# A change to a kernel

A Trainium2 kernel in Tile. Each change is traced through the code before it is run; then its result is given, and at the end why.

## The inputs

From the reference program:

~~~python
D_MODEL = 1024
BATCH = 1
SEQ = 512
DEPTH = 2
DEC_BATCH = 8
DEC_SEQ = 4
PAST_LEN = 4096
PAGE_SIZE = 128
N_MIXERS = 2
N_SSD_LAYERS = (DEPTH + 1) // 2
N_HGRN_LAYERS = DEPTH // 2
SSD_EXPAND = 2
SSD_D_INNER = SSD_EXPAND * D_MODEL
SSD_HEAD_DIM = 64
SSD_N_HEADS = SSD_D_INNER // SSD_HEAD_DIM
SSD_N_GROUPS = 4
SSD_HEADS_PER_GROUP = SSD_N_HEADS // SSD_N_GROUPS
SSD_D_STATE = 128
SSD_CONV_W = 4
SSD_GN = SSD_N_GROUPS * SSD_D_STATE
SSD_CONV_DIM = SSD_D_INNER + 2 * SSD_GN
SSD_IN_DIM = SSD_D_INNER + SSD_CONV_DIM + SSD_N_HEADS
SSD_CHUNK = 64
HGRN_EXPAND = 128
HGRN_N_HEADS = D_MODEL // HGRN_EXPAND
HGRN_DK = HGRN_EXPAND
HGRN_DV = D_MODEL // HGRN_N_HEADS
HGRN_F = HGRN_N_HEADS * HGRN_DK
HGRN_IN_DIM = 2 * HGRN_F + 2 * D_MODEL
HGRN_CHUNK = 32
LB_FLOOR = 1e-20
D_FF = 4 * D_MODEL
EPS = 1e-5
kernel_name = 'hybrid_ssd_hgrn2_decoder_step'
~~~

The reference program's inputs, by name, type and shape:

~~~text
x_prompt: float32 [1, 512, 1024]
x_sample: float32 [8, 4, 1024]
state_ssd_conv: float32 [1, 8, 3, 3072]
state_ssd_ssm: float32 [1, 8, 32, 64, 128]
state_hgrn: float32 [1, 8, 8, 128, 128]
norm_mix_w: float32 [2, 1024]
norm_mlp_w: float32 [2, 1024]
norm_f_w: float32 [1024]
ssd_w_in: float32 [1, 1024, 5152]
ssd_conv_w: float32 [1, 4, 3072]
ssd_conv_b: float32 [1, 3072]
ssd_dt_bias: float32 [1, 32]
ssd_a_log: float32 [1, 32]
ssd_d: float32 [1, 32]
ssd_norm_w: float32 [1, 2048]
ssd_w_out: float32 [1, 2048, 1024]
hgrn_w_in: float32 [1, 1024, 4096]
hgrn_lb_raw: float32 [1, 1024]
hgrn_norm_w: float32 [1, 1024]
hgrn_w_out: float32 [1, 1024, 1024]
mlp_w_up: float32 [2, 1024, 4096]
mlp_w_down: float32 [2, 4096, 1024]
~~~

## The kernel

This version passes the check below. Parts that the changes do not touch are left out, as marked.

~~~python
import dataclasses
from contextlib import ExitStack
import numpy as np
import concourse.bass as bass
import concourse.tile as tile
from concourse import mybir
from concourse._compat import with_exitstack
F32 = mybir.dt.float32
F32R = mybir.dt.float32r
I32 = mybir.dt.int32
AF = mybir.ActivationFunctionType
ALU = mybir.AluOpType
ADD, SUB, MUL, MAX, MIN = ALU.add, ALU.subtract, ALU.mult, ALU.max, ALU.min
P = 128
D = 1024
KT = D // P
NP_ = 512
NS = 32
T = NP_ + NS
HF = T // 2
SEQS = 8
# ... lines 22 to 27 left out
        for _ in range(n):
# ... lines 29 to 32 left out
ORDER = _order("4z0 6i0 6i1 4z1 3i2 o0 i2 o0 i2 o0 i2 o0 2i3 o1 i3 o1 i3 o1 i3 o1 i3 4z2 4z3 4o2 4o3")
# ... lines 34 to 38 left out
U_MLP = U_SSD_OUT + 16
# ... lines 40 to 43 left out
SLOTS = (("p1", 0), ("p2", 1), ("n6", 3), ("q7", 4), ("n5", 6), ("p3", 9), ("q4", 12))
MLP_GROUPS = 4
# ... lines 46 to 81 left out
V_LB = 200
N_VEC = 208
@with_exitstack
def trunk(ctx: ExitStack, tc: tile.TileContext, io):
# ... lines 86 to 89 left out
    wraw = ctx.enter_context(tc.tile_pool(name="wraw", bufs=3))
    wcv = ctx.enter_context(tc.tile_pool(name="wcv", bufs=4))
    psb = ctx.enter_context(tc.tile_pool(name="psb", bufs=2, space=PS))
# ... lines 93 to 102 left out
    nc.scalar.dma_start(vec, io["vec"])
    first = [wraw.tile([P, 1024], F32, tag="raw", name=f"raw{i}") for i in range(2)]
    for u, c, k in ((0, 0, 0), (0, 512, 1), (1, 0, 2), (1, 512, 4), (None, 0, 6)):
        if u is not None:
            nc.sync.dma_start(first[u][:, c : c + 512], io["W"][u][:, c : c + 512])
        k1 = k + 1 if k < 2 else k + 2
        nc.sync.dma_start(xa[:, k:k1], io["xT"][:, k:k1])
    ssq = const.tile([P, T], F32, name="ssq")
    nc.gpsimd.memset(ssq, 0.0)
    nt = ctx.enter_context(tc.tile_pool(name="nt", bufs=2))
    cold = psm.tile([P, 512], F32, tag="mx", name="cold")
    for _ in range(3):
        nc.tensor.matmul(cold, ssq[:, :P], ssq[:, :512], start=True, stop=True)
    ready = {}
    loaded = {("u", i): t for i, t in enumerate(first)}
    state = {"load": 2, "conv": 0}
    loads = [("u", u) for u in range(U_MLP)]
    jobs = [(("u", u), u) for u in range(U_MLP)]
    def plan_mlp(ub, last):
        plan = _mlp_plan(ub, last)
        for x in plan:
            if x[0] in "ud":
                if x[0] == "u" or x[2] == 0:
                    loads.append(("u", x[1]))
                    jobs.append((("u", x[1]), len(loads) - 1))
            else:
                if x[0] == "p1":
                    loads.extend([("v", x[1]), ("u", x[1])])
                if x[0] == "q4":
                    loads.append(("a22", x[1]))
                jobs.append((x, len(loads) - 1))
        return plan
    by_load = {ub + i for ub in (U_MLP, U_MLP2) for i in (1, 2, 3, 4, 5, 6, 8, 9)}
    by_load |= set(range(U_HGRN_OUT, U_HGRN_OUT + 4))
    plans = [plan_mlp(U_MLP, False)]
    hgrn_pairs, hgrn_forms = _hgrn_plan(U_HGRN_IN)
    pair_at = {u: i for i, u in enumerate(hgrn_pairs)}
    for i in range(4 * H_WHOLE):
        loads.append(("u", U_HGRN_IN + i))
# ... lines 142 to 151 stand in the diff
    for u in range(U_HGRN_OUT, U_MLP2):
        loads.append(("u", u))
        jobs.append((("u", u), len(loads) - 1))
    plans.append(plan_mlp(U_MLP2, True))
    place = {key: i for i, (key, _) in enumerate(jobs)}
    mp = {}
    sp = {}
    def load_next():
        kind, u = loads[state["load"]]
        state["load"] += 1
        if kind == "u":
            raw = wraw.tile([P, 1024], F32, tag="raw", name=f"raw{u}")
            nc.sync.dma_start(raw, io["W"][u])
        elif kind == "c":
            raw = wraw.tile([P, 1024], F32, tag="raw", name=f"raw{u}").bitcast(F32R)
            nc.gpsimd.dma_start(raw, io["W"][u])
# ... lines 168 to 173 stand in the diff
                nc.gpsimd.dma_start(loaded["v", u][:, c : c + 512], io["W"][u + 1][:, :512], accum_op=ADD)
        else:
            raw = mp["w"].tile([P, 1024], F32, tag="v", bufs=2, name=f"v{u}")
            nc.sync.dma_start(raw[:, :512], io["W"][u + 1][:, 512:])
            nc.sync.dma_start(raw[:, 512:], io["W"][u][:, :512])
            if u not in pair_at:
                for c in (0, 512):
                    nc.gpsimd.dma_start(raw[:, c : c + 512], io["W"][u + 1][:, :512], accum_op=ADD)
        loaded[kind, u] = raw
    load_next()
    nc.scalar.dma_start(ident, io["ident"])
    def pinned(ins):
        tc.keep_in_program_order(ins)
    def split(raw, hi, lo, eng=None):
        nc.scalar.copy(hi, raw)
        (eng or nc.vector).tensor_tensor(lo, raw, hi.bitcast(F32), SUB)
    def conv_unit():
        if state["conv"] >= len(jobs):
            return
        (kind, u), at = jobs[state["conv"]]
        state["conv"] += 1
        with tc.high_priority() if u > 2 else ExitStack():
            while state["load"] <= min(at + (1 if "h" in mp and u >= U_HGRN_OUT else 3 if mp else 2 if "w" in sp else 1), len(loads) - 1):
                kind_, u_ = loads[state["load"]]
                if kind_ not in "uc" and (not mp or (u_ in pair_at) != ("h" in mp)):
                    break
                load_next()
        with tc.high_priority() if u > 2 and not mp else ExitStack():
            if kind == "u":
                raw = loaded.pop(("u", u))
                hi = halves("whi", u)
                lo = lows.pop(u) if added(u) else halves("wlo", u)
                for a in range(2 if mp and u in by_load else 0):
                    nc.scalar.activation(lo[a], raw[:, 512 * a : 512 * a + 512], AF.Copy, scale=-1.0)
                    nc.gpsimd.dma_start(lo[a], io["W"][u][:, 512 * a : 512 * a + 512], accum_op=ADD)
                for a in range(2):
                    c = raw[:, 512 * a : 512 * a + 512]
                    if added(u) or mp and u in by_load:
                        nc.scalar.copy(hi[a], c)
# ... lines 213 to 218 left out
            elif u in pair_at:
                hi, lo = pair_form(kind, u)
            else:
                hi, lo = form(kind, u)
        ready[kind, u] = (hi, lo)
# ... lines 224 to 228 left out
    def added_low(u):
        raw = loaded["u", u]
        lo = sp["w"].tile([P, 1024], F32R, tag="wlo", bufs=1, name=f"wlo{u}")
        nc.scalar.activation(lo, raw, AF.Copy, scale=-1.0)
        lows[u] = [lo[:, :512], lo[:, 512:]]
        for a in range(2):
            nc.gpsimd.dma_start(lows[u][a], io["W"][u][:, 512 * a : 512 * a + 512], accum_op=ADD)
    def low_ahead(u):
        while ("c", u) not in loaded:
            load_next()
        hi = loaded["c", u]
        lo = mp["w"].tile([P, 1024], F32R, tag="lo12", bufs=2, name=f"lo{u}")
        nc.scalar.activation(lo, hi.bitcast(F32), AF.Copy, scale=-1.0)
        nc.gpsimd.dma_start(lo, io["W"][u], accum_op=ADD)
        lows[u] = lo
    def pair_form(name, u):
        if name in ("p1", "p2"):
            return None, None
        v = loaded["v", u]
        if name == "n6":
# ... lines 249 to 261 stand in the diff
        v = loaded.get(("v", u))
        if name == "n6":
            s2 = mp["w"].tile([P, 512], F32, tag="s2", bufs=1, name=f"s2_{u}")
            nc.vector.tensor_tensor(s2, v[:, :512], a1[:, :512], ADD)
            loaded["s2", u] = s2
        if name == "q7":
            s2 = loaded["s2", u]
            nc.vector.tensor_tensor(s2, s2, a1[:, 512:], ADD)
        raw = {
            "p1": lambda: a1[:, :512], "p2": lambda: a1[:, 512:], "n6": lambda: s2, "q7": lambda: v[:, 512:],
            "n5": lambda: v[:, :512], "p3": lambda: loaded["s2", u], "q4": lambda: loaded["a22", u],
        }[name]()
        hi = wcv.tile([P, 512], F32R, tag="whi", name=f"fh{u}_{name}")
        lo = wcv.tile([P, 512], F32R, tag="wlo", name=f"fl{u}_{name}")
        split(raw, hi, lo)
        return [hi], [lo]
    def halves_of(job):
        (kind, u), _ = job
        return 2 if kind == "u" else 0 if u in pair_at and kind in ("p1", "p2") else 1
# ... lines 281 to 288 stand in the diff
    def take(key):
        i = place[key]
        if mp:
            ahead()
            while state["conv"] <= i:
                state["live"] += halves_of(jobs[state["conv"]])
                conv_unit()
        else:
            while state["conv"] <= min(i + 1, len(jobs) - 1) and jobs[state["conv"]][0][0] == "u":
                conv_unit()
# ... lines 299 to 301 left out
    queues = [[], [], []]
    def tick():
        for q in queues:
            if q:
                q[0][1] -= 1
                while q and q[0][1] <= 0:
                    step(q)
    def step(q):
        try:
            q[0][1] += next(q[0][0])
        except StopIteration:
            left = q.pop(0)[1]
            if q:
                q[0][1] += left
    def background(gen, name, after=None, q=0, wait=1.0):
        i = len(queues[q])
        if after is not None:
            i = max([k + 1 for k, e in enumerate(queues[q]) if e[2] == after], default=0)
        queues[q].insert(i, [gen, wait if i == 0 else 0.0, name])
    def drain(name):
        for q in queues:
            while any(e[2] == name for e in q):
                step(q)
    def block(w, c):
        return w[c // 512][:, c % 512 : c % 512 + P]
    def products(ps, w, ops, first, last, c0=0, step=P, run=0, every=6):
# ... lines 328 to 332 left out
        for i, (k, j) in enumerate(order):
            oh, ol = ops[k]
            a, o = ((w[0], oh), (w[0], ol), (w[1], oh))[j]
            for h in range(2):
                nc.tensor.matmul(
                    ps[:, h, :HF], block(a, c0 + k * step), o[:, h * HF : (h + 1) * HF],
# ... lines 339 to 343 left out
        return psb.tile([P, 2, 512], F32, tag="acc", name=name)
# ... lines 345 to 348 left out
    def newton(ms, n, at=None):
        p = ms.shape[0]
        if at is None:
            r, t, m = (nt.tile([P, n], F32, tag=f"nw{c}", name=f"nw{c}")[:p] for c in "rtm")
        else:
            r, t, m = at
        nc.vector.tensor_scalar(r.bitcast(I32), ms.bitcast(I32), -0.5, 1597463007.0, MUL, ADD)
        nc.vector.tensor_scalar(m, ms, -0.5, None, MUL)
        for _ in range(3):
# ... lines 358 to 361 left out
    def column_sums(ps, parts, n):
        for i, t in enumerate(parts):
            for j in range(4):
                nc.tensor.matmul(
                    ps[32 * j : 32 * j + 32, :n], ones[:, 0:1].to_broadcast([P, 32]), t[:, j * n : (j + 1) * n],
                    start=(i == 0), stop=(i == len(parts) - 1), tile_position=(0, 32 * j),
                )
    def spread(pss, r, n):
        for e in range(2):
            for a in range(2):
                rows = slice(64 * a, 64 * a + 64)
                c = 64 * a + 32 * e
                nc.tensor.matmul(
                    pss[a][:, e * n : (e + 1) * n], ident[rows, c : c + 1].to_broadcast([64, P]), r[rows],
                    start=True, stop=True, tile_position=(64 * a, 0),
                )
    def rstd_steps(scale, name, res, where, wait):
        n = T // 4
        pc = mx(f"{name}_pc")
        column_sums(pc, [ssq], n)
        rb = where.tile([P, T], F32, tag="rb", bufs=1, name=f"{name}_rb")
        r, t, m, ms = (rb[:, i * n : (i + 1) * n] for i in range(4))
        nc.vector.tensor_scalar(ms, pc[:, :n], scale, EPS, MUL, ADD)
        newton(ms, n, (r, t, m))
        yield wait
        pr = [mx(f"{name}_pr{a}") for a in range(2)]
        spread(pr, r, n)
        for a in range(2):
            nc.scalar.copy(rb[:, a * HF : (a + 1) * HF], pr[a][:, :HF])
        res.append(rb)
    def scaled_split(t, col, hi, lo):
        nc.scalar.activation(hi, t, AF.Copy, scale=col)
        nc.vector.scalar_tensor_tensor(lo, t, col, hi.bitcast(F32), MUL, SUB)
    def add_squares(t, first, name):
        if first:
            nc.scalar.activation(ssq[:, :T], t, AF.Square)
        else:
            sq = nt.tile([P, 571], F32, tag="t", name=name)[:, :T]
            nc.scalar.activation(sq, t, AF.Square)
# ... lines 401 to 414 left out
    def last_norm(k):
        nc.scalar.activation(weighted(k), x[k], AF.Copy, scale=vec[:, V_NF + k : V_NF + k + 1])
# ... lines 417 to 422 left out
    def ssd(then):
        es = ExitStack()
        cp = es.enter_context(tc.tile_pool(name="s_const", bufs=1, reuse_waits="tile"))
        pool = es.enter_context(tc.tile_pool(name="s_pool", bufs=1, reuse_waits="tile"))
        p2 = es.enter_context(tc.tile_pool(name="s_p2", bufs=2, reuse_waits="tile"))
        sp["w"] = pool
        wdt = pool.tile([P, KT, NS], F32, tag="bt", name="wdt")
        nc.scalar.dma_start(wdt, io["w_dt"])
        cmask = cp.tile([P, P], F32, name="cmask")
        nc.sync.dma_start(cmask, io["cmask"])
        smask = cp.tile([NS, NS], F32, name="smask")
        nc.sync.dma_start(smask, io["smask"])
        cm = cp.tile([P, SEQS * NS + NS], F32, name="cm")
        nc.gpsimd.memset(cm, 0.0)
        seqrow = cp.tile([P, SEQS], F32, name="seqrow")
        nc.sync.dma_start(seqrow, io["seqrow"])
        sel = cp.tile([P, NS], F32, name="sel")
        nc.sync.dma_start(sel, io["sel"])
        csts = {}
        def conv_state(g):
            csts[g] = cst = cp.tile([P, 6, SEQS, 3], F32, tag="cst", bufs=2, name=f"cst{g}")
            for a, b, n in ((0, 4 * g, 4), (4, 16 + g, 1), (5, 20 + g, 1)):
                nc.sync.dma_start(cst[:, a : a + n], io["conv_in"][:, b : b + n])
# ... lines 446 to 454 left out
        for k in range(KT):
            lo = pool if k < 4 else p2
# ... lines 457 to 460 left out
        for k in range(KT):
            sq = pool.tile([P, T], F32, tag="st" if k % 2 else "xs", bufs=6 if k % 2 else 5, name=f"sn_sq{k}")
# ... lines 463 to 465 left out
            else:
                nc.scalar.activation(sq, x[k], AF.Square)
# ... lines 468 to 474 left out
        def conv_tile(u, ct, cst, dst, rep):
# ... lines 476 to 478 left out
            pre = p2.tile([P, 571], F32, tag="pre", name=f"pre{ct}")
            sv = pre[:, 515:571].rearrange("p (s t) -> p s t", t=7)
            nc.gpsimd.memset(pre[:, 0:3], 0.0)
            with tc.high_priority():
                nc.scalar.copy(pre[:, 3:275], ps[:, 0, :HF])
                nc.scalar.copy(pre[:, 275:515], ps[:, 1, :240])
                nc.scalar.copy(sv[:, :, 3:7], ps[:, 1, 240:HF].rearrange("p (s t) -> p s t", t=4))
            nc.gpsimd.tensor_copy(sv[:, :, 0:3], cst)
            nc.sync.dma_start(io["conv_out"][ct], pre[:, 512:571])
# ... lines 488 to 490 left out
            nc.scalar.activation(acc, pre[:, 0:568], AF.Identity, bias=vh[:, ct : ct + 1], scale=vh[:, wc : wc + 1])
            for i in range(1, 4):
                nc.vector.scalar_tensor_tensor(acc, pre[:, i : i + 568], vh[:, wc + 24 * i : wc + 24 * i + 1], acc, MUL, ADD)
            th_ = nt.tile([P, 571], F32, tag="t", name=f"th{ct}")
# ... lines 495 to 499 left out
            if rep:
                nc.gpsimd.tensor_copy(
                    dst[:, T:640].rearrange("p (a b) -> p a b", b=NS), dst[:, NP_:T].unsqueeze(1).to_broadcast([P, 3, NS])
                )
        def zs_tile(u, g=0, j=0):
            if g == G - 1 and j < 3:
                if j < 2:
                    return p2.tile([P, T], F32, tag="pre", name=f"zs{u}")
# ... lines 508 to 514 left out
        def silu2(u, zs, z):
            th = nt.tile([P, 571], F32, tag="t", name=f"thz{u}")[:, :T]
            nc.scalar.activation(v3(th), z, AF.Tanh, scale=0.5)
            nc.vector.scalar_tensor_tensor(v3(zs), v3(th), 1.0, z, ADD, MUL)
        def first_gates():
# ... lines 520 to 528 left out
            res = []
            background(rstd_steps(1.0 / D, "sn", res, nt, wait=2), "sn", wait=2)
            p2_ = z_product(2, xops)
            drain("sn")
# ... lines 533 to 537 left out
            drain("normed")
            background(dt_steps(pdx), "dt", wait=6)
# ... lines 540 to 546 left out
                t = pool.tile([P, T], F32, tag="st", bufs=6, name=f"xn{k}")
# ... lines 548 to 551 left out
        def scan(g, BT, CT, xs, par):
# ... lines 553 to 560 left out
                w = pool.tile([P, 8, P], F32, tag="st", bufs=6, name=f"w{g}_{c}")
# ... lines 562 to 616 left out
            def states():
                q = len(sts)
                st = pool.tile([P, 2, 512], F32, tag="st", bufs=6, name=f"st{g}_{q}")
# ... lines 620 to 712 left out
            bm = pool.tile([P, SEQS, P], F32R, tag="st", bufs=6, name=f"bm{g}")
# ... lines 714 to 720 left out
            for s in range(SEQS):
                c = s % 4
                nc.tensor.matmul(
                    psi[32 * c : 32 * c + 32, :], cm[:, s * NS : (s + 1) * NS], sts[s // 2][:, s % 2], start=(s < 4), stop=(s >= 4),
                    tile_position=(0, 32 * c),
# ... lines 726 to 731 left out
            for q in range(4):
# ... lines 733 to 736 left out
                for i in range(2):
                    s = 2 * q + i
                    pn = mx(f"pn{g}_{s}")
# ... lines 740 to 757 left out
        def gated_norm(g, zs, ops):
# ... lines 759 to 767 left out
            res = []
            yield from rstd_steps(1.0 / 2048, f"gn{g}", res, nt, wait=5)
# ... lines 770 to 800 left out
            tmp = pool.tile([P, 5, 160], F32, tag="st", bufs=6, name="dt_tmp")
            dcon = pool.tile([P, 448], F32, tag="st", bufs=6, name="dt_const")
# ... lines 803 to 833 left out
            md = pool.tile([NS, SEQS, NS], F32, tag="st", bufs=6, name="dt_md")
# ... lines 835 to 889 left out
        def out_unit(u, g, j):
            if j == 0:
                drain(f"gate{g}")
# ... lines 893 to 902 left out
        for u, (kind, g, j) in enumerate(ORDER):
# ... lines 904 to 906 left out
            else:
                {"i": input_unit, "z": gate_unit, "o": out_unit}[kind](u, g, j)
        sp.clear()
        es.close()
    def mlp(name, plan, v0, then, last=False):
# ... lines 912 to 916 left out
        mp["w"] = ws.enter_context(tc.tile_pool(name=f"{name}_w", bufs=2, reuse_waits="tile"))
        state["live"] = 2 * len(ready)
        res = []
# ... lines 920 to 923 left out
        def operands():
            yield from rstd_steps(1.0 / D, name, res, nt, wait=3)
            yield 3
            for k in range(4):
                n = []
                for j in (k, k + 4):
                    n.append(pool.tile([P, T], F32, tag="a", name=f"{name}_n{j}"))
                    nc.vector.scalar_tensor_tensor(n[-1], x[j], vec[:, v0 + j : v0 + j + 1], res[0], MUL, MUL)
                b11, b12, b21, b22 = n[0][:, :HF], n[0][:, HF:], n[1][:, :HF], n[1][:, HF:]
                bo = [gp.tile([P, HF], F32R, tag=f"b1{c}{k}", bufs=1, name=f"{name}_b1{c}{k}") for c in "hl"]
                split(b11, *bo)
                fops["p1", k] = bo
                yield 1.3
                bo = [gp.tile([P, T], F32R, tag=f"b2{c}{k}", bufs=1, name=f"{name}_b2{c}{k}") for c in "hl"]
                split(n[1], *bo)
                fops["p2", k] = [t[:, :HF] for t in bo]
                fops["p3", k] = [t[:, HF:] for t in bo]
                yield 1
                t12, t34 = (tp.tile([P, T], F32, tag=f"t{c}", name=f"{name}_t{c}{k}") for c in "hl")
                t1, t2, t3, t4 = t12[:, :HF], t12[:, HF:], t34[:, :HF], t34[:, HF:]
                nc.vector.tensor_tensor(t1, b11, b12, SUB)
                nc.vector.scalar_tensor_tensor(t2, t1, -1.0, b22, MUL, SUB)
                nc.vector.tensor_tensor(t3, b12, b22, SUB)
                nc.vector.tensor_tensor(t4, b21, t2, ADD)
                sums.append((k, t12, ("n5", "n6")))
                sums.append((k + 4, t34, ("q7", "q4")))
                yield 1.4
# ... lines 951 to 960 left out
        background(operands(), name, wait=3)
# ... lines 962 to 966 left out
        def g_tiles(u, a):
            nc.scalar.activation(a, a, AF.Square)
# ... lines 969 to 972 left out
        def squared_relu(u, ps):
            a = pool.tile([P, T], F32, tag="a", name=f"a{u}")
            nc.vector.scalar_tensor_tensor(v3(a), ps[:, :, :HF], 0.0, v3(res[0]), MAX, MUL)
# ... lines 976 to 982 left out
        def square_forms(u, a0, a1):
            k = (u - first) % 16 // 2
            (h0, l0), (h1, l1) = g[u], g[u + 1]
            gops["p1", k] = h0[:, :HF], l0[:, :HF]
            gops["p2", k] = h1[:, :HF], l1[:, :HF]
            gops["p3", k] = h1[:, HF:], l1[:, HF:]
# ... lines 989 to 993 left out
            for i, (t, n1, n2) in enumerate(((a1, "q4", "n6"), (a0, "n5", "q7"))):
# ... lines 995 to 998 left out
        def release(n):
            state["live"] -= n
        def seventh(name_, u):
# ... lines 1002 to 1004 left out
            if name_ == "p1":
                banks[u] = {"a": acc_tile(f"pp{u}")[:, 0, :HF]}
            d = banks[u]
            if name_ in ("p2", "q7"):
                d["c" if name_ == "q7" else "b"] = mx(f"pc{u}_{name_}")[:, :HF]
            ps = d[{"p2": "b", "q7": "c", "q4": "c"}.get(name_, "a")]
            hi, lo = take((name_, u))
            for k in range(4):
                oh, ol = ops_[name_, k]
                for j, (w, o) in enumerate(((hi, oh), (hi, ol), (lo, oh))):
                    nc.tensor.matmul(
                        ps, block(w, k * P), o, start=(name_ in ("p1", "p2", "q7") and k == 0 and j == 0),
                        stop=(k == 3 and j == 2), skip_group_check=name_ in ("n6", "n5", "p3", "q4"),
# ... lines 1018 to 1020 left out
            keep = {"p1": "s1", "n6": "sv", "n5": "sw"}.get(name_)
            if keep:
                with tc.high_priority():
                    d[keep] = pool.tile([P, HF], F32, tag=keep, bufs=1 + (keep == "sv"), name=f"{keep}_{u}")
                    nc.scalar.copy(d[keep], ps)
            if down:
                m = r - 8
                x1, x2 = ([x[i][:, :HF], x[i][:, HF:]] for i in (m, m + 1))
                at = {"p1": x1[0], "p2": x1[0], "p3": x1[1], "n6": x2[0], "q4": x2[0], "n5": x2[1], "q7": x2[1]}[name_]
                if keep:
                    nc.vector.tensor_tensor(at, at, d[keep], ADD if name_ == "p1" else SUB)
# ... lines 1032 to 1034 left out
                if q == MLP_GROUPS - 1 and name_ in ("p3", "q4"):
                    then(m + (name_ == "q4"))
                return
            with tc.high_priority():
                if name_ in ("p1", "n6"):
                    d[name_] = pool.tile([P, T], F32, tag="a", name=f"a{u}_{name_}")
                if name_ == "p2":
                    nc.vector.tensor_tensor(d["p1"][:, :HF], ps, d["s1"], ADD)
                if name_ == "n5":
                    nc.vector.tensor_tensor(d["n6"][:, HF:], d["c"], d["sw"], SUB)
                if name_ == "q4":
                    nc.vector.tensor_tensor(d["n6"][:, :HF], ps, d["sv"], SUB)
                if name_ == "p3":
                    nc.scalar.activation(d["p1"][:, HF:], ps, AF.Relu)
            if name_ == "p2":
                nc.scalar.activation(d["p1"][:, :HF], d["p1"][:, :HF], AF.Relu)
            if name_ == "p3":
                g_tiles(u, d["p1"])
            if name_ == "q4":
                nc.scalar.activation(d["n6"], d["n6"], AF.Relu)
                g_tiles(u + 1, d["n6"])
                square_forms(u, d["p1"], d["n6"])
        g = {}
        acc = {}
        held = []
        for x_ in plan:
            if x_[0] == "u":
                if x_[1] == first + 7:
                    drain(name)
                    background(split_sums(), name, wait=1)
                held.append((x_[1], up(x_[1])))
                release(2)
                if len(held) == 2 or res:
                    if not res:
                        while not res:
                            step(queues[0])
# ... lines 1071 to 1073 left out
            elif x_[0] == "d":
# ... lines 1075 to 1093 left out
            else:
                if queues[0] and queues[0][0][2] == name:
                    drain(name)
                seventh(*x_)
        es.close()
        mp.clear()
    def hgrn(then):
        es = ExitStack()
        cp = es.enter_context(tc.tile_pool(name="h_const", bufs=1, reuse_waits="tile"))
        pool = es.enter_context(tc.tile_pool(name="h_pool", bufs=1, reuse_waits="tile"))
        mp["w"] = pool
        mp["h"] = True
        state["live"] = 2 * len(ready)
        lmask = cp.tile([P, 5, NS], F32, name="lmask")
        nc.sync.dma_start(lmask, io["lmask"])
        slmask = cp.tile([NS, 3, NS], F32, name="slmask")
        nc.sync.dma_start(slmask, io["slmask"])
        qm = cp.tile([P, SEQS * NS], F32, name="h_qm")
        nc.gpsimd.memset(qm, 0.0)
        att = cp.tile([P, 4, P], F32, name="h_att")
        nc.gpsimd.memset(att, 0.0)
        seqrow = cp.tile([P, SEQS], F32, name="h_seqrow")
        nc.sync.dma_start(seqrow, io["seqrow"])
# ... lines 1117 to 1119 left out
        nc.sync.dma_start(sel, io["sel"])
        raw = vec[:, V_LB : V_LB + 8]
        mx_ = cp.tile([P, 8], F32, name="lb_max")
        nc.vector.tensor_tensor(mx_, raw, raw, MAX)
        p = cp.tile([P, 8], F32, name="lb_p")
        nc.vector.tensor_tensor(p, raw, mx_, SUB)
# ... lines 1126 to 1132 left out
        nc.vector.tensor_scalar(lbf, lb, 1e-20, None, MAX)
        olb = cp.tile([P, 8], F32, name="olb")
        nc.vector.tensor_scalar(olb, lb, -1.0, 1.0, MUL, ADD)
        res = []
        u0 = U_HGRN_IN
        v0 = V_NMIX1
        fops = {}
        sums = []
        heads = [{} for _ in range(8)]
        ops = [None] * 8
# ... lines 1143 to 1150 stand in the diff
                for j in (k, k + 4):
                    n.append(nt.tile([P, 571], F32, tag="t", name=f"hn_n{j}")[:, :T])
                    nc.vector.scalar_tensor_tensor(n[-1], x[j], vec[:, v0 + j : v0 + j + 1], res[0], MUL, MUL)
                b11, b12, b21, b22 = n[0][:, :HF], n[0][:, HF:], n[1][:, :HF], n[1][:, HF:]
                bo = [t[:, k % 2 * HF : k % 2 * HF + HF] for t in b1[k // 2]]
                split(b11, *bo)
                fops["p1", k] = bo
                yield 3
                bo = [pool.tile([P, T], F32R, tag=f"b2{c}{k}", name=f"hn_b2{c}{k}") for c in "hl"]
                split(n[1], *bo)
                fops["p2", k] = [t[:, :HF] for t in bo]
                fops["p3", k] = [t[:, HF:] for t in bo]
                yield 3
                t12, t34 = (pool.tile([P, T], F32, tag=f"o{c}{k}", name=f"hn_t{c}{k}") for c in "hl")
                t1, t2, t3, t4 = t12[:, :HF], t12[:, HF:], t34[:, :HF], t34[:, HF:]
                nc.vector.tensor_tensor(t1, b11, b12, SUB)
                nc.vector.scalar_tensor_tensor(t2, t1, -1.0, b22, MUL, SUB)
                nc.vector.tensor_tensor(t3, b12, b22, SUB)
                nc.vector.tensor_tensor(t4, b21, t2, ADD)
                sums.append((k, t12, ("n5", "n6")))
                sums.append((k + 4, t34, ("q7", "q4")))
                yield 4
# ... lines 1173 to 1178 left out
        def product(u):
# ... lines 1180 to 1182 left out
            state["live"] -= 2
            return ps
        def target(u):
            h, j = divmod(u - u0, 4)
            d = heads[h]
            if j == 0 and "QQ" not in d:
                qk = pool.tile([P, 2 * T + 640], F32, tag="q", bufs=2, name=f"q{h}")
                d["QQ"] = qk[:, : 2 * T].rearrange("p (a b) -> p a b", a=2)
                d["q"], d["K"] = qk[:, :T], qk[:, 2 * T :]
# ... lines 1192 to 1200 stand in the diff
            nc.scalar.activation(sg, t, AF.Sigmoid)
            nc.vector.tensor_tensor(t, t, sg, MUL)
        def complete(u):
            h, j = divmod(u - u0, 4)
            hc = slice(h, h + 1)
            d = heads[h]
            if j == 0:
                gate(d["q"], f"sq{h}")
            if j == 1:
                f, K = d["f"], d["K"]
                nf = K[:, :T]
                nc.scalar.activation(nf, f, AF.Sigmoid, scale=-1.0)
                nc.scalar.activation(f, f, AF.Sigmoid)
                nc.scalar.activation(f, f, AF.Identity, scale=olb[:, hc], bias=lbf[:, hc])
                nc.vector.tensor_tensor(d["QQ"][:, 1], d["q"], f, MUL)
                nc.scalar.activation(nf, nf, AF.Copy, scale=olb[:, hc])
                background(levels(h, d["QQ"], K, f, d), f"hl{h}", wait=4.5)
            if j == 2:
                d["vz"] = d["v"]
            if j == 3:
                gate(d["g"], f"sg{h}")
        def project(u, ps):
            t = target(u)
            nc.vector.tensor_tensor(v3(t), ps[:, :, :HF], v3(res[0]), MUL)
            complete(u)
        banks = {}
        def seventh(name, u):
            if name == "p1":
# ... lines 1229 to 1231 left out
            if name == "p2":
                d["b"] = mx(f"hb{u}")[:, :HF]
            ps = d[{"p2": "b", "q7": "c", "q4": "c"}.get(name, "a")]
            hi, lo = take((name, u))
            if name in ("p1", "p2"):
                c = slice(0, 512) if name == "p1" else slice(512, 1024)
                hi, lo = [loaded["c", u][:, c]], [lows[u][:, c]]
            n = 0
            for k in range(4):
                oh, ol = fops[name, k]
                for j, (w, o) in enumerate(((hi, oh), (hi, ol), (lo, oh))):
                    nc.tensor.matmul(
                        ps, block(w, k * P), o, start=(name in ("p1", "p2", "q7") and n == 0),
                        stop=(n == 11), skip_group_check=name in ("n6", "n5", "p3", "q4"),
# ... lines 1246 to 1249 left out
            if name not in ("p1", "p2"):
                state["live"] -= 1
            if name == "p1" and u != hgrn_pairs[-1]:
                low_ahead(hgrn_pairs[pair_at[u] + 1])
            keep = {"p1": "s1", "n6": "sv", "n5": "sw"}.get(name)
            with tc.high_priority():
                if keep:
                    d[keep] = pool.tile([P, HF], F32, tag="sv" if keep == "sv" else "sw", bufs=1 + (keep == "sv"), name=f"{keep}_{u}")
                    nc.scalar.copy(d[keep], ps)
                if name == "p2":
                    nc.vector.tensor_tensor(target(u)[:, :HF], ps, d["s1"], ADD)
                if name == "n5":
                    nc.vector.tensor_tensor(target(u + 1)[:, HF:], d["c"], d["sw"], SUB)
                if name == "q4":
                    nc.vector.tensor_tensor(target(u + 1)[:, :HF], ps, d["sv"], SUB)
                if name == "p3":
                    nc.scalar.copy(target(u)[:, HF:], ps)
            if name == "p3":
                complete(u)
            if name == "q4":
                complete(u + 1)
            if u == hgrn_pairs[-1] and name in ("p1", "p3"):
                free["b1" if name == "p1" else "b2"] = True
                for h in [h for h in late if h in ((4, 5) if name == "p1" else (6, 7))]:
                    late.remove(h)
                    split_o(h)
            tick()
        def split_o(h):
            if h >= 4 and not free["b1" if h < 6 else "b2"]:
                late.append(h)
# ... lines 1280 to 1285 left out
        def levels(h, QQ, K, f, d):
# ... lines 1287 to 1293 left out
            while s < P:
                pa = mx(f"pa{h}_{s}")
                if s < 32:
                    n = 2 if s == 1 else 1
                    pv4 = pa[:, : 4 * n * NS].rearrange("p (c n i) -> p c n i", n=n, i=NS)
                    for c in range(4):
                        for b in range(4):
                            bs = slice(c * P + b * NS, c * P + (b + 1) * NS)
                            nc.tensor.matmul(
                                pv4[b * NS : (b + 1) * NS, c], K[:, bs], QQ[:, 2 - n :, bs], start=True, stop=True,
                                tile_position=(0, b * NS),
# ... lines 1305 to 1312 left out
                    if s == 1:
                        nc.vector.tensor_tensor(ac, pv4[:, :, 0], sel.unsqueeze(1).to_broadcast([P, 4, NS]), MUL)
                    nc.vector.copy_predicated(ac, lmask[:, lev : lev + 1].bitcast(I32).to_broadcast([P, 4, NS]), pv4[:, :, n - 1])
                    lev += 1
                else:
                    for c in range(4):
                        for b in range(0, P, 2 * s):
                            o = c * P + b
                            nc.tensor.matmul(
                                pa[b : b + s, c * s : (c + 1) * s], K[:, o : o + s], Q[:, o + s : o + 2 * s],
                                start=True, stop=True, tile_position=(0, b),
                            )
                    for b in range(0, P, 2 * s):
                        nc.scalar.copy(att[b : b + s, :, b + s : b + 2 * s], pa[b : b + s, : 4 * s].rearrange("p (c i) -> p c i", i=s))
# ... lines 1327 to 1332 left out
                nc.vector.tensor_tensor(Tn.unsqueeze(2), tv[:, :, 0:1], tv[:, :, 1:2], MUL)
                if s == 16:
                    for b in range(0, P, NS):
                        nc.scalar.copy(att[b : b + NS, :, b : b + NS], ac[b : b + NS])
                if s == 2:
                    d["Ts"] = Tn[:, NP_ // 4 : T // 4]
                    nc.gpsimd.tensor_copy(
                        K[:, T:640].rearrange("p (a b) -> p a b", b=NS), K[:, sc].unsqueeze(1).to_broadcast([P, 3, NS])
# ... lines 1341 to 1346 left out
                if s == 16 and h < 7 or s == 8 and h == 7:
                    assert "vz" in d
# ... lines 1349 to 1351 left out
            background(states(h, d), f"hs{h}", q=1)
        def values(h, d):
            vz = d["vz"]
            pv = mx(f"pv{h}")
            for c in range(4):
                cs = slice(c * P, (c + 1) * P)
                nc.tensor.transpose(pv[:, cs], vz[:, cs], ident)
            vt = pool.tile([P, 4, P], F32, tag="vt", name=f"vt{h}")
            nc.scalar.copy(vt.rearrange("p a b -> p (a b)"), pv)
            vr = pool.tile([P, P], F32, tag="vr", name=f"vr{h}")
            nc.gpsimd.tensor_copy(
                vr.rearrange("p (a b) -> p a b", b=NS), vz[:, NP_:T].unsqueeze(1).to_broadcast([P, 4, NS])
            )
            pvs = mx(f"pvs{h}")
            nc.tensor.transpose(pvs[:, :P], vr, ident)
            vs = pool.tile([P, P], F32, tag="vs", name=f"vs{h}")
            nc.scalar.copy(vs, pvs[:, :P])
            vq = pool.tile([P, P], F32, tag="vq", name=f"vq{h}")
            nc.scalar.copy(vq.bitcast(F32R), vs)
            for r in (32, 96):
                rs = slice(r, r + 32)
                nc.vector.tensor_tensor(vq[rs], vs[rs], vq[rs], SUB)
            d.update(vt=vt, vs=vs, vq=vq)
        def states(h, d):
# ... lines 1376 to 1390 stand in the diff
                nc.vector.tensor_tensor(
                    vm, vq.unsqueeze(1).to_broadcast([P, 4, P]),
                    seqrow[:, 4 * i : 4 * i + 4].unsqueeze(2).to_broadcast([P, 4, P]), MUL,
                )
                return vm
            vm = values_of(0)
            yield pace
            pS = mx(f"pS{h}")
            for c in range(4):
                nc.tensor.matmul(pS[:, c * P : (c + 1) * P], kt[:, c], vt[:, c], start=True, stop=True)
            S = pool.tile([P, 4, P], F32, tag="S", name=f"S{h}")
            nc.scalar.copy(S[:, 0], pS[:, :P])
            for c in range(1, 4):
                nc.vector.scalar_tensor_tensor(S[:, c], S[:, c - 1], Tt[:, c : c + 1], pS[:, c * P : (c + 1) * P], MUL, ADD)
            nc.sync.dma_start(io["hgrn_p"][h], S[:, 3])
            yield 0.5 * pace
            pz = mx(f"pz{h}")
            for s in range(SEQS):
                c = s % 4
                nc.tensor.matmul(
                    pz[32 * c : 32 * c + 32, :P], qm[:, s * NS : (s + 1) * NS], st[:, s], start=(s < 4), stop=(s >= 4), tile_position=(0, 32 * c)
                )
            nc.tensor.transpose(pz[:, P : 2 * P], K[:, NP_:], ident)
            zi = o2[:, 4]
            nc.scalar.copy(zi, pz[:, :P])
            kq = pool.tile([P, P], F32R, tag="kq", name=f"kq{h}")
            nc.scalar.copy(kq, pz[:, P : 2 * P])
            nc.vector.tensor_tensor(kq[64:], pz[64:, P : 2 * P], kq[64:].bitcast(F32), SUB)
            yield 0.5 * pace
            po = mx(f"po{h}")
            for c in range(4):
                cs = slice(c * P, (c + 1) * P)
                nc.tensor.matmul(po[:, cs], att[:, c], vt[:, c], start=True, stop=(c == 0))
                if c > 0:
                    nc.tensor.matmul(po[:, cs], Q[:, cs], S[:, c - 1], start=False, stop=True)
            pzs = pz[:, 2 * P : 3 * P]
            nc.tensor.matmul(pzs[:NS, :P], sel, zi, start=True, stop=False)
            nc.tensor.matmul(pzs[:NS, :P], sats[:, 0], vs[:NS], start=False, stop=True)
# ... lines 1429 to 1436 stand in the diff
            yield pace
            for i in range(2):
                pn = mx(f"pn{h}_{i}")
                nc.tensor.matmul(pn, kq, vm.rearrange("p s v -> p (s v)"), start=True, stop=True)
                for j in range(4):
                    s = 4 * i + j
# ... lines 1443 to 1455 stand in the diff
                nc.tensor.transpose(pt[:, c * P : (c + 1) * P], o2[:, c], ident)
            nc.tensor.transpose(pts[:, :NS], o2[:NS, 4], ident[:NS, :NS])
            g = d["g"]
            wcol = vec[:, V_HGRNN + h : V_HGRNN + h + 1]
            nc.vector.scalar_tensor_tensor(g[:, :NP_], pt, wcol, g[:, :NP_], MUL, MUL)
            nc.vector.scalar_tensor_tensor(g[:, NP_:], pts[:, :NS], wcol, g[:, NP_:], MUL, MUL)
# ... lines 1462 to 1473 stand in the diff
        for i, (name, u) in enumerate(hgrn_forms):
            if i < 4:
                with tc.high_priority():
                    split_sums(2 * i, 2 * i + 2)
            seventh(name, u)
        u = U_HGRN_OUT
        for half_ in range(2):
            if half_:
                drain("hs7")
            for m in range(4):
# ... lines 1484 to 1489 left out
                state["live"] -= 2
        es.close()
        mp.clear()
    def finish(w, ops, pss):
# ... lines 1494 to 1496 left out
        for h in range(2):
            hs = slice(h * HF, (h + 1) * HF)
            sqs = []
            for m, (hi, lo), ps in zip(ms2, w, pss):
# ... lines 1501 to 1507 left out
                nc.scalar.activation(sq, x[m][:, hs], AF.Square)
# ... lines 1509 to 1518 left out
            r, t, m_, ms = (rb[:, i * n : (i + 1) * n] for i in range(4))
            nc.vector.tensor_scalar(ms, pc[:, :n], 1.0 / D, EPS, MUL, ADD)
            newton(ms, n, (r, t, m_))
            pr = mx(f"fn_pr{h}")
            for j in range(4):
                nc.tensor.matmul(
                    pr[:, j * n : (j + 1) * n], ident[:, 32 * j : 32 * j + 1].to_broadcast([P, P]), r, start=True, stop=True
                )
            nc.scalar.copy(rb, pr[:, :HF])
# ... lines 1528 to 1534 left out
            for i, (k0, k1) in enumerate(((0, 2), (5, 7), (2, 5), (7, 8))):
                (nc.scalar if k0 >= 5 else nc.sync).dma_start(io["yT"][k0:k1, :, hs].rearrange("k p t -> p k t"), y[:, k0:k1])
# ... lines 1537 to 1541 left out
_OUT = {
# ... lines 1543 to 1545 left out
    "ssm_s": (G, P, SEQS, 512),
    "hgrn_p": (8, P, P),
    "hgrn_s": (8, P, SEQS, P),
}
def _constants():
# ... lines 1551 to 1555 left out
    same = (j[:, None] // 4) == (j[None, :] // 4)
    c["smask"] = (same & (j[None, :] >= j[:, None])).astype(np.float32)
    c["seqcol"] = np.ascontiguousarray(
        np.broadcast_to((j[None, :] // 4 == np.arange(SEQS)[:, None]).astype(np.float32), (P, SEQS, NS))
    )
    c["seqrow"] = ((i[:, None] % NS) // 4 == np.arange(SEQS)[None, :]).astype(np.float32)
# ... lines 1562 to 1574 left out
def _layout(inp):
    f = {k: np.asarray(v) for k, v in inp.items()}
    a = {}
    xa = np.concatenate([f["x_prompt"].reshape(NP_, D), f["x_sample"].reshape(NS, D)], axis=0)
# ... lines 1579 to 1590 left out
    for kind, g, j in ORDER:
        if kind == "i":
            units.append(xc[4 * g + j : 4 * g + j + 1] if j < 4 else (bc, cc)[j - 4][g : g + 1])
        elif kind == "z":
# ... lines 1595 to 1597 left out
    def mlp(l, last):
        w1, w2 = up(f["mlp_w_up"][l]), f["mlp_w_down"][l]
        ts = []
        for q in range(MLP_GROUPS):
            d = down(w2[1024 * q : 1024 * (q + 1)]).copy()
            ms = slice(2, KT - 2 if last and q == MLP_GROUPS - 1 else KT)
            d[ms] = d[ms].reshape(-1, P, KT // 2, 2, P).transpose(0, 1, 3, 2, 4).reshape(-1, P, 1024)
# ... lines 1605 to 1613 left out
    a["W"] = np.concatenate(units, axis=0)
# ... lines 1615 to 1628 left out
    a["conv_in"] = np.ascontiguousarray(f["state_ssd_conv"][0].reshape(SEQS, 3, 24, P).transpose(3, 2, 0, 1))
    a["ssm_in"] = np.ascontiguousarray(
        f["state_ssd_ssm"][0].reshape(SEQS, G, 8 * 64, P).transpose(1, 3, 0, 2)
    )
    a["hgrn_in"] = np.ascontiguousarray(f["state_hgrn"][0].transpose(1, 2, 0, 3))
    a.update(_constants())
    return a
def _build(arrays):
    import concourse.bacc as bacc
    nc = bacc.Bacc("TRN2", target_bir_lowering=False, num_devices=1)
    io = {n: nc.dram_tensor(f"in_{n}", v.shape, mybir.dt.from_np(v.dtype), kind="ExternalInput").ap() for n, v in arrays.items()}
    for n, s in _OUT.items():
        io[n] = nc.dram_tensor(f"out_{n}", s, F32, kind="ExternalOutput").ap()
    with tile.TileContext(nc) as tc:
        trunk(tc, io)
    return nc
def kernel(**inputs):
    from concourse.bass_utils import run_bass_kernel_spmd
# ... lines 1647 to 1650 left out
    y = o["yT"].reshape(D, T).T
    co = o["conv_out"].reshape(24 * P, 59)
    conv_p = co[:, 0:3].T.reshape(1, 1, 3, 3072)
    conv_s = co[:, 3:].reshape(3072, SEQS, 7)[:, :, 4:].transpose(1, 2, 0).reshape(1, SEQS, 3, 3072)
    ssm_p = o["ssm_p"].reshape(G, P, 8, 64).transpose(0, 2, 3, 1).reshape(1, 1, 32, 64, P)
    ssm_s = o["ssm_s"].reshape(G, P, SEQS, 8, 64).transpose(2, 0, 3, 4, 1).reshape(1, SEQS, 32, 64, P)
    hgrn_p = o["hgrn_p"].reshape(1, 1, 8, P, P)
    hgrn_s = o["hgrn_s"].transpose(2, 0, 1, 3).reshape(1, SEQS, 8, P, P)
    c = np.ascontiguousarray
    return (
        c(y[:NP_]).reshape(1, NP_, D), c(y[NP_:]).reshape(SEQS, 4, D), c(conv_p), c(ssm_p), c(hgrn_p),
        c(conv_s), c(ssm_s), c(hgrn_s),
    )
~~~

## The check

Each version is built for the chip and then run in the instruction-level simulator with its race detector on. The run must end, and the outputs must be finite and agree with the reference within bounds. A version can fail by a data race, a semaphore race, a deadlock, NaN or inf, wrong values, a read of memory that it has not written, or a refusal by the build. The simulator fills memory that was never written with NaN and refuses most reads of bytes that still belong to an earlier tile. Tile gives a tile its slot at its first write; tiles of one tag take their slots in the order in which the code first writes them, while other ready work may be reordered; a deadlock over slots is found when the kernel is built.

## Change 1, to the kernel above

~~~diff
--- before.py
+++ after.py
@@ -142,10 +142,10 @@
         jobs.append((("u", U_HGRN_IN + i), len(loads) - 1))
     at = {}
     for v in hgrn_pairs:
-        for kind in ("c", "v", "a22", "va"):
+        for kind in ("c", "v", "a22", "va", "a12"):
             at[kind, v] = len(loads)
             loads.append((kind, v))
-    until = {"p1": ("va", 0), "p2": ("c", 1), "n6": ("v", 1), "q7": ("a22", 1), "n5": ("va", 1), "p3": ("va", 1), "q4": ("va", 1)}
+    until = {"p1": ("va", 0), "p2": ("c", 1), "n6": ("v", 1), "q7": ("a22", 1), "n5": ("va", 1), "p3": ("a12", 1), "q4": ("a12", 1)}
     for name, u in hgrn_forms:
         kind, j = until[name]
         jobs.append(((name, u), at.get((kind, u + 2 * j), len(loads) - 1) - 3))
@@ -168,6 +168,9 @@
         elif kind == "a22":
             raw = mp["w"].tile([P, 512], F32, tag="a22", bufs=2 if u in pair_at else 1, name=f"a22_{u}")
             nc.sync.dma_start(raw, io["W"][u + 1][:, 512:])
+        elif kind == "a12":
+            raw = mp["w"].tile([P, 512], F32, tag="a12", bufs=1, name=f"a12_{u}")
+            nc.sync.dma_start(raw, io["W"][u][:, 512:])
         elif kind == "va":
             raw = None
             for c in (0, 512):
@@ -249,13 +252,14 @@
             s2 = mp["w"].tile([P, 512], F32, tag="s2", bufs=1, name=f"s2_{u}")
             nc.vector.tensor_tensor(s2, v[:, 512:], loaded["a22", u], ADD)
             loaded["s2", u] = s2
+        if name == "p3":
+            s2 = loaded["s2", u]
+            nc.vector.tensor_tensor(s2, s2, loaded["a12", u], ADD)
         raw = {"n6": ("s2", 0), "q7": ("v", 512), "n5": ("v", 0), "p3": ("s2", 0), "q4": ("a22", 0)}[name]
         raw = loaded[raw[0], u][:, raw[1] : raw[1] + 512]
         hi = wcv.tile([P, 512], F32R, tag="whi", name=f"fh{u}_{name}")
         lo = wcv.tile([P, 512], F32R, tag="wlo", name=f"fl{u}_{name}")
         split(raw, hi, lo)
-        if name == "q7":
-            nc.gpsimd.dma_start(loaded["s2", u], io["W"][u][:, 512:], accum_op=ADD)
         return [hi], [lo]
     def form(name, u):
         a1 = loaded["u", u]
@@ -281,8 +285,7 @@
     def ahead():
         while state["conv"] < len(jobs):
             (kind, u), _ = jobs[state["conv"]]
-            late = kind == "p3" and u in pair_at
-            if state["live"] + halves_of(jobs[state["conv"]]) > (2 if late else 4):
+            if state["live"] + halves_of(jobs[state["conv"]]) > 4:
                 break
             state["live"] += halves_of(jobs[state["conv"]])
             conv_unit()
@@ -1143,8 +1146,6 @@
         free = {"b1": False, "b2": False}
         late = []
         def operands():
-            yield from rstd_steps(1.0 / D, "hn", res, nt, wait=3)
-            yield 3
             b1 = [[pool.tile([P, T], F32R, tag=f"b1{c}{i}", name=f"hn_b1{c}{i}") for c in "hl"] for i in range(2)]
             for k in range(4):
                 n = []
@@ -1192,9 +1193,9 @@
             if j == 1 and "f" not in d:
                 d["f"] = pool.tile([P, T], F32, tag="f", name=f"f{h}")
             if j == 2 and "v" not in d:
-                d["v"] = pool.tile([P, T], F32, tag="ev", bufs=2, name=f"vz{h}")
+                d["v"] = pool.tile([P, T], F32, tag="ev", name=f"vz{h}")
             if j == 3 and "g" not in d:
-                d["g"] = pool.tile([P, T], F32, tag="g", bufs=3, name=f"g{h}")
+                d["g"] = pool.tile([P, T], F32, tag="g", bufs=2, name=f"g{h}")
             return d["qfvg"[j]]
         def gate(t, name):
             sg = nt.tile([P, 571], F32, tag="t", name=name)[:, :T]
@@ -1376,15 +1377,15 @@
             vt, vs, vq, Tt, Ts, sats, K = (d[i] for i in ("vt", "vs", "vq", "Tt", "Ts", "sats", "K"))
             Q = d["QQ"][:, 1]
             pace = PACE_STATES if h < 7 else 1.6
-            st = pool.tile([P, SEQS, P], F32, tag="hst", name=f"hst{h}")
+            st = pool.tile([P, SEQS, P], F32, tag="hst", bufs=2, name=f"hst{h}")
             nc.sync.dma_start(st, io["hgrn_in"][h])
             pk = mx(f"pk{h}")
             for c in range(4):
                 cs = slice(c * P, (c + 1) * P)
                 nc.tensor.transpose(pk[:, cs], K[:, cs], ident)
-            kt = pool.tile([P, 4, P], F32, tag="kt", name=f"kt{h}")
+            o2 = pool.tile([P, 5, P], F32, tag="o2", name=f"o2{h}")
+            kt = o2[:, :4]
             nc.scalar.copy(kt.rearrange("p a b -> p (a b)"), pk)
-            o2 = pool.tile([P, 5, P], F32, tag="o2", name=f"o2{h}")
             nc.vector.tensor_copy(steps(qm[:, :1], (36, SEQS), (1, 4)), steps(Q[:, NP_ : NP_ + 1], (4, SEQS), (1, 4)))
             def values_of(i):
                 vm = pool.tile([P, 4, P], F32R, tag="vm", name=f"vm{h}_{i}")
@@ -1429,8 +1430,10 @@
             ms = pool.tile([P, 5], F32, tag="oms", bufs=2, name=f"oms{h}")
             nc.gpsimd.memset(ms, 1.0)
             for c in range(4):
-                nc.scalar.activation(o2[:, c], po[:, c * P : (c + 1) * P], AF.Square, accum_out=ms[:, c : c + 1])
-            nc.scalar.activation(o2[:NS, 4], pzs[:NS, :P], AF.Square, accum_out=ms[:NS, 4:5])
+                nc.scalar.activation(kt[:, c], po[:, c * P : (c + 1) * P], AF.Square, accum_out=ms[:, c : c + 1])
+            nc.scalar.activation(kt[:NS, 0], pzs[:NS, :P], AF.Square, accum_out=ms[:NS, 4:5])
+            nc.scalar.copy(o2[:, :4].rearrange("p a b -> p (a b)"), po)
+            nc.scalar.copy(o2[:NS, 4], pzs[:NS, :P])
             nc.gpsimd.tensor_scalar(ms, ms, 1.0 / P, EPS, MUL, ADD)
             r = pool.tile([P, 5], F32, tag="or", bufs=2, name=f"or{h}")
             nc.gpsimd.tensor_tensor(r, ms, half, ALU.pow)
@@ -1443,13 +1446,11 @@
                     nc.vector.scalar_tensor_tensor(st[:, s], st[:, s], Ts[:, s : s + 1], pn[:, j * P : (j + 1) * P], MUL, ADD)
                 if i == 0:
                     vm = values_of(1)
-                else:
-                    for c in range(4):
-                        nc.scalar.activation(o2[:, c], po[:, c * P : (c + 1) * P], AF.Copy, scale=r[:, c : c + 1])
-                    nc.scalar.activation(o2[:NS, 4], pzs[:NS, :P], AF.Copy, scale=r[:NS, 4:5])
                 yield pace
             nc.sync.dma_start(io["hgrn_s"][h], st)
             yield pace
+            nc.vector.tensor_tensor(o2[:, :4], o2[:, :4], r[:, :4].unsqueeze(2).to_broadcast([P, 4, P]), MUL)
+            nc.vector.tensor_scalar(o2[:NS, 4], o2[:NS, 4], r[:NS, 4:5], None, MUL)
             pt = mx(f"pt{h}")
             pts = mx(f"pts{h}")
             for c in range(4):
@@ -1462,12 +1463,12 @@
             split_o(h)
             yield pace
         sc = slice(NP_, T)
-        background(operands(), "hn", q=2, wait=3)
+        background(rstd_steps(1.0 / D, "hn", res, nt, wait=6), "hr", wait=6)
         first = [product(u0 + i) for i in range(2)]
-        while not res:
-            step(queues[2])
+        drain("hr")
         for i in range(2):
             project(u0 + i, first[i])
+        background(operands(), "hn", q=2)
         for i in range(2, 4 * H_WHOLE):
             project(u0 + i, product(u0 + i))
         drain("hn")
~~~

### Trace

1. The hunks, in order.
- Load plan: each pair gains a fifth load "a12"; "p3" and "q4" are keyed to ("a12", 1).
- `load_next`: new tile `a12_{u}`, [P, 512] F32, tag "a12", bufs=1, from `io["W"][u][:, 512:]`.
- `pair_form`: a VectorE add `s2 += a12` at "p3" replaces the accumulating DMA into `s2` at "q7".
- `ahead`: the `late` limit of 2 for "p3" goes.
- `operands`: the rstd steps move out.
- `target`: "ev" goes from 2 bufs to 1, "g" from 3 to 2.
- `states`: "hst" gets 2 bufs; tag "kt" goes and `kt = o2[:, :4]`.
- Squares go to `kt`; `po` and `pzs` are copied raw into `o2`.
- The scaled ScalarE copies go; two VectorE scalings come before the transposes.
- Tail: rstd runs as "hr" on queue 0; `operands()` is queued after the first two projections.

2. Space in `h_pool`, per partition. Added: a12 2048, hst 8·128·4 = 4096, total 6144 B. Removed: ev 544·4 = 2176, g 2176, kt 2048, total 6400 B. The pool shrinks by 256 B.

3. Load indices. Let the first pair's loads start at L, so c0=L, v0=L+1, a22_0=L+2, va0=L+3, a12_0=L+4, c1=L+5, v1=L+6, a22_1=L+7, va1=L+8, a12_1=L+9. A job's `at` is the index minus 3, and `conv_unit` loads up to `at + 3` while `u < U_HGRN_OUT`. So p1 loads to L+3, p2 to L+5, n6 to L+6, q7 to L+7, n5 to L+8, p3 and q4 to L+9. `loaded["a12", u0]` exists from p2 on, well before p3 reads it. For the last pair, p2's key is missing, the default is `len(loads) - 1`, and that index is its own a12. The name is always defined in time.

4. The single a12 slot. `conv_unit` for ("p3", pair 0) runs its `load_next()` loop first, which traces the DMA into `a12_1`. Only then does `pair_form` trace the add that reads `a12_0`. With bufs=1 the write of `a12_1` waits for the release of `a12_0`, which follows that add. Does the add depend on anything behind the DMA? It reads `s2` (from `v` and `a22_0`, written at n6) and `a12_0`, all loaded earlier, and it follows the n6 `split` that reads `s2`. The add runs on VectorE, and Tile places the DMA once the slot is free. The next a12 tile is first needed at p3 of pair 1. No cycle forms here.

5. Value of `s2`. Before, `io["W"][u][:, 512:]` was accumulated into `s2` after q7's split; now the same bytes arrive through SBUF and are added before p3's split. Both are fp32 sums of the same terms. The add has two SBUF inputs from partition 0, same shape. The removed `late` limit only delayed the p3 split; at most 4 halves stay live, equal to `wcv` bufs=4.

6. `kt` inside `o2`, run for one head.
- `nc.scalar.copy(kt..., pk)` is now the first write of `o2{h}`; it fills columns 0..511 of 640.
- `pS` matmuls read `kt[:, c]`, c=0..3.
- `zi = o2[:, 4]` is written by `nc.scalar.copy(zi, pz[:, :P])` into columns 512..639, disjoint from `kt`, and read by `matmul(pzs[:NS, :P], sel, zi, ...)`.
- The squares overwrite `kt[:, c]` after the `pS` reads; Tile tracks this write-after-read on one tile. Only `accum_out` into `ms` matters.
- `nc.scalar.copy(o2[:, :4]..., po)` overwrites the scratch; `o2[:NS, 4]` gets `pzs` after the read of `zi`.
No printed line reads `kt` as keys after the squares. All are ScalarE reads of PSUM and SBUF writes, which are legal.

7. Scaling. `o2[:, :4] * r[:, :4]` broadcast along the last axis gives o2[p, c, v]·r[p, c], as `scale=r[:, c:c+1]` did. `r` has 128 rows written, since `ms` is set to 1.0 first. `tensor_scalar` covers rows 0..31 of column block 4, which are the rows the transpose reads. `po` and `pz` are now released earlier, which lowers pressure on "mx".

8. The o2 slot. `o2{h+1}` is first written at the start of `states(h+1)`. All `states` generators sit on queue 1, and `step` advances only `q[0]`, so the transposes that last read `o2{h}` are traced before that write.

9. Tail order. `drain("hr")` steps queue 0 until the generator ends, so `res.append(rb)` precedes `project` and `operands`, both readers of `res[0]`. `drain("hn")` spans all queues and precedes `split_sums`. The "rb" tile is the same as before.

10. "ev" at one slot. `vz{h}` is read in `values(h, d)`, reached from `levels` at s == 16 (s == 8 for head 7); the call is in left-out lines 1349 to 1351. `vz{h+1}` is first written by `target` at j == 2, at p2 of the pair (j=2, 3). `levels(h)` is queued at `complete` of j == 1 and has the 7 products of pair (h; 2, 3) plus the 7 of pair (h+1; 0, 1) to advance. It must also end before `levels(h+1)` runs on the same queue. If `values(h)` were traced later, the write would wait for TensorE transposes that need an "mx" bank. The pace per level is left out, so this cannot be counted; the margin is about fourteen products.

11. "g" at two slots is tighter. `g{h}` is first written at n5 of pair (h; 2, 3). It is last read in `states(h)` and `split_o(h)`. `g{h+2}` needs `g{h}` released, 28 products later. For h ≥ 4, `split_o` is deferred: `if h >= 4 and not free[...]: late.append(h)`. The deferred splits run at p1 (heads 4, 5) and p3 (6, 7) of the last pair, (7; 2, 3).
If `split_o(4)` reads `g4`, then `g6`, written at n5 of (6; 2, 3), needs the slot of g4 or g5, neither released until the last p1. That p1 is many products later and needs `d["c"]`, "sw" and the PSUM banks that the n5 write releases, which would be a cycle.
The same count with bufs=3: g4, g5 and g6 hold the three slots, and g7 is written at n5 of the last pair, after the p1 that splits 4 and 5. So 3 fits exactly.

12. Testing step 11. `states(h)` writes its gated result into `g` in place (`scalar_tensor_tensor(g[:, :NP_], pt, wcol, g[:, :NP_], ...)`) and then calls `split_o(h)`, so `g` is the only holder of the result. The deferral is printed, and `free` is set only at `hgrn_pairs[-1]`. The body of `split_o` and the pair order are left out. With head order and b1/b2 still read by every pair's matmuls until the last p1 and p3, g4 and g5 stay live. The write of g6 at n5 waits for a slot; "sw" has bufs=1, so p1's `s1` copy of the next pair waits for that write, and the last p1 lies behind it. The release of g4 needs that p1. The cycle closes.

13. Weighing. The a12 path, the `o2` reuse and the tail order close. "ev" at one slot is a possible stall. The two-slot "g" tag against the deferred splits of heads 4 and 5 gives a slot cycle on every schedule, and it is found at build. The forecast is a deadlock.

Verdict before the run: it deadlocks (chance of passing: 10 in 100).

### Result

The version deadlocked.

~~~text
DeadlockException: Deadlock detected!
Tile oh4_14401 (needed by I-14403, InstTensorCopy from kernel.py::191) is waiting for a slot of tag 'b1h0' of pool 'h_pool' (bufs=1); all of that tag's slots are held by hn_b1h0_10785.
Tile g6_14065 (needed by I-14066, InstTensorTensor from kernel.py::1263) is waiting for a slot of tag 'g' of pool 'h_pool' (bufs=2); all of that tag's slots are held by g4_13011, g5_13540.
Tile fh148_n5_14207 (needed by I-14209, InstTensorCopy from kernel.py::191) is waiting for a slot of tag 'whi' of pool 'wcv' (bufs=4); all of that tag's slots are held by fh146_p3_13965, fh146_q4_14090, fh148_n6_13998, fh148_q7_14033.
Tile s1_148_14109 (needed by I-14110, InstTensorCopy from kernel.py::1259) is waiting for a slot of tag 'sw' of pool 'h_pool' (bufs=1); all of that tag's slots are held by sw_146_14063.
Tile hp150_14357 (needed by I-14362, InstMatmult from kernel.py::1244) is waiting for a slot of tag 'acc' of pool 'psb' (bufs=2); all of that tag's slots are held by hp146_13839, hp148_14089.
Tile raw154_14704 (needed by I-14705, InstDMACopy from kernel.py::164) is waiting for a slot of tag 'raw' of pool 'wraw' (bufs=3); all of that tag's slots are held by raw150_13948, raw152_14595, raw153_14597.
Tile s2_150_14298 (needed by I-14299, InstTensorTensor from kernel.py::253) is waiting for a slot of tag 's2' of pool 'h_pool' (bufs=1); all of that tag's slots are held by s2_148_13996.
Tile oh5_14405 (needed by I-14407, InstTensorCopy from kernel.py::191) is waiting for a slot of tag 'b1h1' of pool 'h_pool' (bufs=1); all of that tag's slots are held by hn_b1h1_10787.
If the tiles on a line above must be live at the same time, raise bufs= for their tag or give some of them another tag.
  line 1649, in kernel: nc = _build(arrays)
  line 1643, in _build: with tile.TileContext(nc) as tc:
~~~

## Trying a fix

Steps 11 and 12 found it: `g6` waits on tag 'g' (bufs=2), held by `g4` and `g5`, while `oh4` and `oh5` wait for `b1h0` and `b1h1`. Three slots are needed. One fewer pair "a22" slot pays for the third.

~~~diff
--- before.py
+++ after.py
@@ -167,5 +167,5 @@
             nc.gpsimd.dma_start(raw, io["W"][u])
         elif kind == "a22":
-            raw = mp["w"].tile([P, 512], F32, tag="a22", bufs=2 if u in pair_at else 1, name=f"a22_{u}")
+            raw = mp["w"].tile([P, 512], F32, tag="a22", bufs=1, name=f"a22_{u}")
             nc.sync.dma_start(raw, io["W"][u + 1][:, 512:])
         elif kind == "a12":
@@ -1196,5 +1196,5 @@
                 d["v"] = pool.tile([P, T], F32, tag="ev", name=f"vz{h}")
             if j == 3 and "g" not in d:
-                d["g"] = pool.tile([P, T], F32, tag="g", bufs=2, name=f"g{h}")
+                d["g"] = pool.tile([P, T], F32, tag="g", bufs=3, name=f"g{h}")
             return d["qfvg"[j]]
         def gate(t, name):
~~~

`g6` gets a slot and `g7` comes after the last p1, which lets heads 4 and 5 go. The third slot costs 2176 B; the a22 cut returns 2048 B, so `h_pool` stays 128 B below the original. The next a22 load must now wait for the current q4 split, which needs nothing from that load. Left-out pacing and the single "ev" slot remain the risks. Chance of passing: 77 in 100.

The patched version deadlocked.

~~~text
DeadlockException: Deadlock detected!
Tile a22_130_11471 (needed by I-11472, InstDMACopy from kernel.py::170) is waiting for a slot of tag 'a22' of pool 'h_pool' (bufs=1); all of that tag's slots are held by a22_128_11300.
Tile v134_11942 (needed by I-11943, InstDMACopy from kernel.py::180) is waiting for a slot of tag 'v' of pool 'h_pool' (bufs=2); all of that tag's slots are held by v130_11462, v132_11723.
Tile a12_132_11893 (needed by I-11894, InstDMACopy from kernel.py::173) is waiting for a slot of tag 'a12' of pool 'h_pool' (bufs=1); all of that tag's slots are held by a12_130_11605.
Tile raw138_12365 (needed by I-12366, InstDMACopy from kernel.py::167) is waiting for a slot of tag 'raw' of pool 'wraw' (bufs=3); all of that tag's slots are held by raw132_11607, raw134_11895, raw136_12117.
[cut]
~~~

### A second try, on top of the first

The 'g' slots are absent from the printed part, and the patch brought a fault of its own; the message is cut. `a22_130` waits on tag 'a22' (now bufs=1), held by `a22_128`. The first message's numbers show why: `fh148_n6_13998` and `fh148_q7_14033` come before `fh146_q4_14090`, so the form order interleaves pairs. The n6 form of 130 needs `a22_130` before the q4 form of 128 has read and freed `a22_128`, and forms take 'whi' slots in that order. Two 'a22' slots are required. The third 'g' slot stays, so its 2176 B must come from elsewhere: `S` can take over `kt`, whose last reads are the `pS` matmuls before `S` is written. Its own 2048 B tag then goes.

~~~diff
--- before.py
+++ after.py
@@ -167,5 +167,5 @@
             nc.gpsimd.dma_start(raw, io["W"][u])
         elif kind == "a22":
-            raw = mp["w"].tile([P, 512], F32, tag="a22", bufs=1, name=f"a22_{u}")
+            raw = mp["w"].tile([P, 512], F32, tag="a22", bufs=2 if u in pair_at else 1, name=f"a22_{u}")
             nc.sync.dma_start(raw, io["W"][u + 1][:, 512:])
         elif kind == "a12":
@@ -1400,5 +1400,5 @@
             for c in range(4):
                 nc.tensor.matmul(pS[:, c * P : (c + 1) * P], kt[:, c], vt[:, c], start=True, stop=True)
-            S = pool.tile([P, 4, P], F32, tag="S", name=f"S{h}")
+            S = kt
             nc.scalar.copy(S[:, 0], pS[:, :P])
             for c in range(1, 4):
~~~

Both slot cycles close: a22 has its two slots again, and g6 has a third. Space comes to 256 + 2048 - 2176 = 128 B below the original pool. `S` is read by the `po` matmuls and the output DMA before the squares overwrite `kt`, an order that Tile keeps within one tile. The square into `kt[:, 3]` now waits for that DMA. The single "ev" slot and left-out pacing remain the risks. Chance of passing: 77 in 100.

The patched version passed the check.

The passing run confirms three "g" slots, two pair "a22" slots and `S = kt` together; it was not run on a chip. The patch cures the fault for the check. No run shows that `S = kt` was needed for space. It gives up only the fall to two "g" slots and the separate `S` buffer: the square into `kt[:, 3]` must now wait for the `hgrn_p` DMA. The first try's "which needs nothing from that load" guessed at the left-out form order and was false.

## Why change 1 failed

The rule that decides it comes from the message: tiles that must be live together need as many slots. Three "g" tiles are live before the last p1. The kernel before the change had the same postponed `split_o`, protected by `bufs=3`.

The first try broke the same rule for "a22": when the next pair's n6 is converted before this pair's q4, both pairs' a22 tiles are live, so that tag needs two slots.

On a chip. The build stops while the instructions are being ordered, so no program exists and nothing reaches a chip.

The trace in hindsight. Steps 11 and 12 decided it. Two steps wrongly took the pairs to run one after another. `SLOTS` puts p3 and q4 at 9 and 12 in a period of 7, so they fall among the next pair's forms. Step 4 misplaced the next a12 load: p2 of the next pair already loads past it before p3's `conv_unit` (`raw150_13948` precedes `fh146_p3_13965`), though its conclusion stands. Step 10's margin of about fourteen products is too large: by `SLOTS`, nine products lie between the q4 that queues `levels(h)` and the p2 that writes `vz{h+1}`. The space sums of step 2 and the load indices of step 3 recount correctly.

Steps 10 to 12 rested on left-out lines: the pair order, the pace of `levels`, the body of `split_o`. The first message supports the assumed order of pairs and adds a link through 'acc', where `hp150` waits.

The doubt of step 10 is settled for the simulator: the patched version keeps "ev" at one slot. It also keeps the a12 path and `kt` inside `o2`, where `kt` now holds `S` as well.

To carry over. When a change lowers `bufs` for a tag, find each tile's last reader, including readers postponed through a list such as `late` or placed after the next pair's first forms, and count that tile together with the tiles of its tag first written after it and before that reader can run. If more of these tiles than `bufs` must be live together and the reader depends on the blocked write, the build deadlocks.
